# Attention scores moved from single fp32 matmuls to split float32r products on paired 64-row PE tiles, with new transposed q/k and exponential buffers

A Trainium2 kernel in Tile, reviewed for correctness before it was run.

## The reference

~~~python
import math
import jax, jax.numpy as jnp
from jax import lax
import numpy as np
D_MODEL = 1024
BATCH = 1
SEQ = 512
DEPTH = 2
N_MIXERS = 2
N_ATTN_LAYERS = (DEPTH + 1) // 2
N_GMLP_LAYERS = DEPTH // 2
D_FF = 2816
DIFF_HEADS = 8
DIFF_HEAD_DIM = D_MODEL // DIFF_HEADS // 2
DIFF_V_DIM = 2 * DIFF_HEAD_DIM
DIFF_QK_WIDTH = DIFF_HEADS * 2 * DIFF_HEAD_DIM
DIFF_V_WIDTH = DIFF_HEADS * DIFF_V_DIM
Q_BLOCK = 128
GMLP_HALF = 2 * D_MODEL
GMLP_GROUPS = 8
GMLP_CHUNK = 128
RMS_EPS = 1e-6
LN_EPS = 1e-5
kernel_name = "hybrid_diffattn_chunked_sgu_macaron"
def _rmsnorm(x, g):
    xf = x.astype(jnp.float32)
    y = xf * lax.rsqrt(jnp.mean(xf * xf, axis=-1, keepdims=True) + RMS_EPS)
    return (y * g.astype(jnp.float32)).astype(x.dtype)
def _layernorm(x, g, b):
    xf = x.astype(jnp.float32)
    mu = jnp.mean(xf, axis=-1, keepdims=True)
    xc = xf - mu
    var = jnp.mean(xc * xc, axis=-1, keepdims=True)
    y = xc * lax.rsqrt(var + LN_EPS) * g.astype(jnp.float32) + b.astype(jnp.float32)
    return y.astype(x.dtype)
def _swiglu_ffn(x, w_gate_up, w_down):
    g, u = jnp.split(x @ w_gate_up, 2, axis=-1)
    return (jax.nn.silu(g) * u) @ w_down
def _lambda_init(layer_idx):
    return 0.8 - 0.6 * math.exp(-0.3 * layer_idx)
def _diff_attention(h, w_in, w_out, q_norm, k_norm, lq1, lk1, lq2, lk2, subln, lam_init):
    B, S, _ = h.shape
    H, d, dv = DIFF_HEADS, DIFF_HEAD_DIM, DIFF_V_DIM
    q, k, v = jnp.split(h @ w_in, [DIFF_QK_WIDTH, 2 * DIFF_QK_WIDTH], axis=-1)
    q = _rmsnorm(q.reshape(B, S, H, 2, d), q_norm) * (d ** -0.5)
    k = _rmsnorm(k.reshape(B, S, H, 2, d), k_norm)
    v = v.reshape(B, S, H, dv)
    lam = (jnp.exp(jnp.sum(lq1.astype(jnp.float32) * lk1.astype(jnp.float32)))
           - jnp.exp(jnp.sum(lq2.astype(jnp.float32) * lk2.astype(jnp.float32)))
           + lam_init)
    outs = []
    for i in range(S // Q_BLOCK):
        L = (i + 1) * Q_BLOCK
        q_blk = q[:, i * Q_BLOCK:L]
        s = jnp.einsum('bqhcd,bkhcd->bhcqk', q_blk, k[:, :L]).astype(jnp.float32)
        qpos = i * Q_BLOCK + jnp.arange(Q_BLOCK)
        kpos = jnp.arange(L)
        mask = kpos[None, :] <= qpos[:, None]
        p = jax.nn.softmax(jnp.where(mask, s, -jnp.inf), axis=-1)
        a = (p[:, :, 0] - lam * p[:, :, 1]).astype(v.dtype)
        outs.append(jnp.einsum('bhqk,bkhe->bqhe', a, v[:, :L]))
    o = jnp.concatenate(outs, axis=1)
    o = _rmsnorm(o, subln) * (1.0 - lam_init)
    return o.reshape(B, S, DIFF_V_WIDTH) @ w_out
def _chunked_sgu(h, w_in, b_in, ln_g, ln_b, w_s, b_s, w_out, b_out):
    B, S, _ = h.shape
    z = jax.nn.gelu(h @ w_in + b_in, approximate=False)
    u, v = jnp.split(z, 2, axis=-1)
    v = _layernorm(v, ln_g, ln_b)
    nc = S // GMLP_CHUNK
    gc = GMLP_HALF // GMLP_GROUPS
    v = v.reshape(B, nc, GMLP_CHUNK, GMLP_GROUPS, gc)
    causal = jnp.tril(jnp.ones((GMLP_CHUNK, GMLP_CHUNK), dtype=bool))
    w = jnp.where(causal, w_s, 0.0)
    s = jnp.einsum('gts,bnsgc->bntgc', w, v) + jnp.transpose(b_s)[None, None, :, :, None]
    gated = u * s.reshape(B, S, GMLP_HALF)
    return gated @ w_out + b_out
def setup_inputs(seed: int = 0) -> dict:
    key = jax.random.key(seed)
    ks = jax.random.split(key, 32)
    f32 = jnp.float32
    nrm = lambda k, shape, scale: jax.random.normal(k, shape, f32) * scale
    gain = lambda k, shape: 1.0 + 0.02 * jax.random.normal(k, shape, f32)
    NA, NG = N_ATTN_LAYERS, N_GMLP_LAYERS
    return {
        "x": jax.random.normal(ks[0], (BATCH, SEQ, D_MODEL), f32),
        "ffn1_norm": gain(ks[1], (DEPTH, D_MODEL)),
        "ffn1_w_gate_up": nrm(ks[2], (DEPTH, D_MODEL, 2 * D_FF), D_MODEL ** -0.5),
        "ffn1_w_down": nrm(ks[3], (DEPTH, D_FF, D_MODEL), D_FF ** -0.5),
        "mix_norm": gain(ks[4], (DEPTH, D_MODEL)),
        "ffn2_norm": gain(ks[5], (DEPTH, D_MODEL)),
        "ffn2_w_gate_up": nrm(ks[6], (DEPTH, D_MODEL, 2 * D_FF), D_MODEL ** -0.5),
        "ffn2_w_down": nrm(ks[7], (DEPTH, D_FF, D_MODEL), D_FF ** -0.5),
        "attn_w_in": nrm(ks[8], (NA, D_MODEL, 2 * DIFF_QK_WIDTH + DIFF_V_WIDTH), D_MODEL ** -0.5),
        "attn_w_out": nrm(ks[9], (NA, DIFF_V_WIDTH, D_MODEL), DIFF_V_WIDTH ** -0.5),
        "attn_q_norm": gain(ks[10], (NA, DIFF_HEAD_DIM)),
        "attn_k_norm": gain(ks[11], (NA, DIFF_HEAD_DIM)),
        "attn_lambda_q1": nrm(ks[12], (NA, DIFF_HEAD_DIM), 0.1),
        "attn_lambda_k1": nrm(ks[13], (NA, DIFF_HEAD_DIM), 0.1),
        "attn_lambda_q2": nrm(ks[14], (NA, DIFF_HEAD_DIM), 0.1),
        "attn_lambda_k2": nrm(ks[15], (NA, DIFF_HEAD_DIM), 0.1),
        "attn_subln": gain(ks[16], (NA, DIFF_V_DIM)),
        "gmlp_w_in": nrm(ks[17], (NG, D_MODEL, 2 * GMLP_HALF), D_MODEL ** -0.5),
        "gmlp_b_in": nrm(ks[18], (NG, 2 * GMLP_HALF), 0.02),
        "gmlp_ln_g": gain(ks[19], (NG, GMLP_HALF)),
        "gmlp_ln_b": nrm(ks[20], (NG, GMLP_HALF), 0.02),
        "gmlp_w_s": nrm(ks[21], (NG, GMLP_GROUPS, GMLP_CHUNK, GMLP_CHUNK), 0.5 * GMLP_CHUNK ** -0.5),
        "gmlp_b_s": gain(ks[22], (NG, GMLP_GROUPS, GMLP_CHUNK)),
        "gmlp_w_out": nrm(ks[23], (NG, GMLP_HALF, D_MODEL), GMLP_HALF ** -0.5),
        "gmlp_b_out": nrm(ks[24], (NG, D_MODEL), 0.02),
    }
def reference(x, ffn1_norm, ffn1_w_gate_up, ffn1_w_down, mix_norm, ffn2_norm, ffn2_w_gate_up,
              ffn2_w_down, attn_w_in, attn_w_out, attn_q_norm, attn_k_norm, attn_lambda_q1,
              attn_lambda_k1, attn_lambda_q2, attn_lambda_k2, attn_subln, gmlp_w_in, gmlp_b_in,
              gmlp_ln_g, gmlp_ln_b, gmlp_w_s, gmlp_b_s, gmlp_w_out, gmlp_b_out):
    for i in range(DEPTH):
        x = x + 0.5 * _swiglu_ffn(_rmsnorm(x, ffn1_norm[i]), ffn1_w_gate_up[i], ffn1_w_down[i])
        h = _rmsnorm(x, mix_norm[i])
        j = i // N_MIXERS
        if i % N_MIXERS == 0:
            x = x + _diff_attention(h, attn_w_in[j], attn_w_out[j], attn_q_norm[j], attn_k_norm[j],
                                    attn_lambda_q1[j], attn_lambda_k1[j], attn_lambda_q2[j],
                                    attn_lambda_k2[j], attn_subln[j], _lambda_init(i))
        else:
            x = x + _chunked_sgu(h, gmlp_w_in[j], gmlp_b_in[j], gmlp_ln_g[j], gmlp_ln_b[j],
                                 gmlp_w_s[j], gmlp_b_s[j], gmlp_w_out[j], gmlp_b_out[j])
        x = x + 0.5 * _swiglu_ffn(_rmsnorm(x, ffn2_norm[i]), ffn2_w_gate_up[i], ffn2_w_down[i])
    return x
_first_inputs = setup_inputs
def setup_inputs(seed=0):
    import zlib
    import numpy as np
    out = dict(_first_inputs(seed))
    spreads = {}
    factors = {'ffn1_norm': 4.045,
     'ffn2_norm': 6.298,
     'attn_q_norm': 3.806,
     'attn_k_norm': 4.125,
     'attn_lambda_q2': 8.0,
     'attn_subln': 13.327,
     'gmlp_b_in': 5.564,
     'gmlp_ln_g': 64.0,
     'gmlp_ln_b': 64.0,
     'gmlp_b_s': 52.304,
     'gmlp_b_out': 34.592}
    for name, (base, spread) in spreads.items():
        noise = np.random.default_rng([zlib.crc32(name.encode()), seed]).standard_normal(out[name].shape)
        drawn = base * np.exp(spread * noise) if base else spread * noise
        out[name] = __import__('jax').numpy.asarray(drawn.astype(out[name].dtype))
    for name, factor in factors.items():
        out[name] = (out[name] * factor).astype(out[name].dtype)
    return out
_narrow_inputs = setup_inputs
def setup_inputs(seed=0):
    out = dict(_narrow_inputs(seed))
    wider = {'gmlp_ln_g': 8.78, 'gmlp_ln_b': 8.38, 'gmlp_b_s': 3.73, 'gmlp_b_out': 3.74}
    for name, times in wider.items():
        mean = out[name].mean()
        out[name] = (mean + times * (out[name] - mean)).astype(out[name].dtype)
    return out
_drawn_inputs = setup_inputs
def setup_inputs(seed=0):
    import zlib
    import numpy as np
    out = dict(_drawn_inputs(seed))
    spreads = {}
    factors = {}
    for name, (base, spread) in spreads.items():
        noise = np.random.default_rng([zlib.crc32(name.encode()), seed]).standard_normal(out[name].shape)
        drawn = base * np.exp(spread * noise) if base else spread * noise
        out[name] = __import__('jax').numpy.asarray(drawn.astype(out[name].dtype))
    for name, factor in factors.items():
        out[name] = (out[name] * factor).astype(out[name].dtype)
    return out
~~~

## The kernel before

This version passed the check below.

~~~python
import math
from contextlib import ExitStack
import concourse.bass as bass
import concourse.tile as tile
from concourse import mybir
from concourse.masks import make_identity
from concourse._compat import with_exitstack
F32 = mybir.dt.float32
F32R = mybir.dt.float32r
BF16 = mybir.dt.bfloat16
I32 = mybir.dt.int32
AF = mybir.ActivationFunctionType
ALU = mybir.AluOpType
AX = mybir.AxisListType
P = 128
S = 512
NT = S // P
D = 1024
KT = D // P
FF = 2816
FT = FF // P
FH = FT // 2
H = 8
HD = 64
G = 8
RMS_EPS = 1e-6
LN_EPS = 1e-5
LAM_INIT = 0.8 - 0.6 * math.exp(-0.3 * 0)
MASK = -1e30
RSQRT_MAGIC = float(0x5F3759DF)
C_GAIN = 0
C_BOUT = 48
C_SUBLN = 56
C_QN = 57
C_KN = 58
C_BU = 59
C_LAM = 75
N_SMALL = C_LAM + 4 * HD
DOWN_CUT = 6
O_BUFS = 4
U_BUFS = 4
QK_BUFS = 5
BANKS = {"pp": 4, "ps": 3, "po": 1}
HOP = 0.2
END = "end"
@with_exitstack
def kernel_body(
    ctx: ExitStack,
    tc: tile.TileContext,
    xT: bass.AP,
    small: bass.AP,
    gate_up: bass.AP,
    down: bass.AP,
    w_qk: bass.AP,
    w_v: bass.AP,
    w_ao: bass.AP,
    w_gv: bass.AP,
    w_gu: bass.AP,
    w_go: bass.AP,
    w_s: bass.AP,
    b_s: bass.AP,
    b_in: bass.AP,
    ln_g: bass.AP,
    ln_b: bass.AP,
    out: bass.AP,
):
    nc = tc.nc
    const = ctx.enter_context(tc.tile_pool(name="const", bufs=1))
    acts = ctx.enter_context(tc.tile_pool(name="acts", bufs=1))
    wraw = ctx.enter_context(tc.tile_pool(name="wraw", bufs=2))
    wsplit = ctx.enter_context(tc.tile_pool(name="wsplit", bufs=5))
    stat = ctx.enter_context(tc.tile_pool(name="stat", bufs=2))
    psum = ctx.enter_context(tc.tile_pool(name="psum", bufs=8, space=bass.MemoryType.PSUM))
    def bank(name, tag="ps"):
        return psum.tile([P, 512], F32, tag=tag, name=name, bufs=BANKS[tag])
    sm = const.tile([P, N_SMALL], F32, name="sm")
    x = [acts.tile([P, S], F32, name=f"x{k}") for k in range(KT)]
    xh = [acts.tile([P, S], F32R, name=f"xh{k}") for k in range(KT)]
    xl = [acts.tile([P, S], F32R, name=f"xl{k}") for k in range(KT)]
    ident = const.tile([P, P], F32, name="ident")
    make_identity(nc, ident)
    ident_b = const.tile([P, P], BF16, name="ident_b")
    make_identity(nc, ident_b)
    mask_b = const.tile([P, P], BF16, name="mask_b")
    nc.gpsimd.memset(mask_b, 0.0)
    nc.gpsimd.affine_select(
        out=mask_b, in_=mask_b, compare_op=ALU.is_ge, fill=MASK, base=0,
        pattern=[[-1, P]], channel_multiplier=1,
    )
    ones = const.tile([P, P], F32, name="ones")
    nc.vector.memset(ones, 1.0)
    ones_r = const.tile([P, P], F32R, name="ones_r")
    nc.scalar.activation(ones_r, ones, AF.Copy)
    def f32(ap):
        return ap.bitcast(F32)
    def load(src, n, name):
        raw = wraw.tile([P, 2048], F32, tag="raw", name=name)
        nc.sync.dma_start(raw[:, :n], src)
        return raw
    def split(raw, lo, n, name):
        wh = wsplit.tile([P, 1024], F32R, tag="wh", name=name + "h")
        wl = wsplit.tile([P, 1024], F32R, tag="wl", name=name + "l")
        nc.scalar.activation(wh[:, :n], raw[:, lo:lo + n], AF.Copy)
        nc.vector.tensor_tensor(wl[:, :n], raw[:, lo:lo + n], f32(wh[:, :n]), op=ALU.subtract)
        return wh, wl
    def mm3(ps, sh, sl, mh, ml, start, stop):
        nc.tensor.matmul(ps, sh, mh, start=start, stop=False)
        nc.tensor.matmul(ps, sh, ml, start=False, stop=False)
        nc.tensor.matmul(ps, sl, mh, start=False, stop=stop)
    def rsqrt(v, n, name):
        y = stat.tile([P, n], F32, tag=f"rs_y{n}", name=name + "y")
        t = stat.tile([P, n], F32, tag=f"rs_t{n}", name=name + "t")
        nc.vector.tensor_scalar(
            y.bitcast(I32), v.bitcast(I32), -0.5, RSQRT_MAGIC, op0=ALU.mult, op1=ALU.add
        )
        for _ in range(3):
            nc.vector.tensor_tensor(t, y, y, op=ALU.mult)
            nc.vector.scalar_tensor_tensor(t, t, -0.5, v, op0=ALU.mult, op1=ALU.mult)
            nc.vector.scalar_tensor_tensor(y, t, 1.5, y, op0=ALU.add, op1=ALU.mult)
        return y
    class Norm:
        def __init__(self, layer, kind, name):
            self.g0 = C_GAIN + (layer * 3 + kind) * KT
            self.name = name
            self.acc = stat.tile([P, S], F32, tag="sqacc", name=name + "acc", bufs=1)
        def add(self, k):
            self.halves(k)
            self.square(k)
        def halves(self, k):
            g = sm[:, self.g0 + k:self.g0 + k + 1]
            nc.scalar.activation(xh[k], x[k], AF.Copy, scale=g)
            nc.vector.scalar_tensor_tensor(xl[k], x[k], g, f32(xh[k]), op0=ALU.mult, op1=ALU.subtract)
        def square(self, k):
            if k == 0:
                nc.scalar.activation(self.acc, x[k], AF.Square)
            else:
                sq = stat.tile([P, S], F32, tag="sq", name=f"{self.name}sq{k}")
                nc.scalar.activation(sq, x[k], AF.Square)
                nc.vector.tensor_tensor(self.acc, self.acc, sq, op=ALU.add)
        def rstd(self):
            ps = bank(self.name + "ss", "po")
            for n in range(NT):
                nc.tensor.matmul(
                    ps[:, n:n + 1], self.acc[:, n * P:(n + 1) * P], ones[:, 0:1], start=True, stop=True
                )
            v = stat.tile([P, NT], F32, tag="rs_v4", name=self.name + "v")
            nc.vector.tensor_scalar(v, ps[:, :NT], 1.0 / D, RMS_EPS, op0=ALU.mult, op1=ALU.add)
            return rsqrt(v, NT, self.name)
        def rows(self, r):
            rh = stat.tile([P, NT], F32R, tag="rh", name=self.name + "rh")
            rl = stat.tile([P, NT], F32, tag="rl", name=self.name + "rl")
            nc.vector.tensor_scalar(rh, r, 1.0, None, op0=ALU.mult)
            nc.vector.tensor_tensor(rl, r, f32(rh), op=ALU.subtract)
            ps = bank(self.name + "rb", "po")
            for part, half in ((f32(rh), "h"), (rl, "l")):
                dg = stat.tile([P, NT, P], F32R, tag="sq", name=f"{self.name}dg{half}")
                nc.vector.tensor_tensor(
                    dg,
                    ident.unsqueeze(1).broadcast_to([P, NT, P]),
                    part.unsqueeze(2).broadcast_to([P, NT, P]),
                    op=ALU.mult,
                )
                nc.tensor.matmul(
                    ps, ones_r, dg.rearrange("p a b -> p (a b)"), start=(half == "h"), stop=(half == "l")
                )
            rb = stat.tile([P, S], F32, tag="rb", name=self.name + "rbs", bufs=1)
            nc.scalar.activation(rb, ps, AF.Copy)
            return rb
    def begin(norm):
        raw = wraw.tile([P, 2048], F32, tag="raw", name="w0")
        cuts = [(0, 1), (1, 2), (2, 4), (4, 6), (6, 8)]
        for a, b in cuts:
            for k in range(a, b):
                nc.sync.dma_start(x[k], xT[k])
            nc.sync.dma_start(raw[:, a * 256:b * 256], gate_up[0, 0][:, a * 256:b * 256])
        nc.sync.dma_start(sm[:, C_BOUT:], small[:, C_BOUT:])
        parts = [
            [wsplit.tile([P, 1024], F32R, tag=t, name=f"w0{q}{t}") for t in ("wh", "wl")] for q in range(2)
        ]
        for a, b in cuts:
            wh, wl = parts[a // 4]
            src, dst = raw[:, a * 256:b * 256], slice(a % 4 * 256, (a % 4 + b - a) * 256)
            norm.halves(a)
            nc.scalar.activation(wh[:, dst], src, AF.Copy)
            nc.vector.tensor_tensor(wl[:, dst], src, f32(wh[:, dst]), op=ALU.subtract)
            for k in range(a + 1, b):
                norm.halves(k)
        for k in range(KT):
            norm.square(k)
        return parts
    def ffn(layer, which, norm, nxt):
        f = layer * 2 + which
        nm = f"f{f}"
        with ExitStack() as c:
            hp = c.enter_context(tc.tile_pool(name=nm + "h", bufs=1, reuse_waits="tile"))
            tp = c.enter_context(tc.tile_pool(name=nm + "t", bufs=2, reuse_waits="tile"))
            def gated(j, jj, ps):
                gt = tp.tile([P, S], F32, tag="gt", name=f"{nm}g{j}")
                nc.vector.tensor_tensor(gt, ps[0], rb, op=ALU.mult)
                nc.scalar.activation(gt, gt, AF.Silu)
                ut = tp.tile([P, S], F32, tag="ut", name=f"{nm}u{j}")
                nc.vector.tensor_tensor(ut, ps[1], rb, op=ALU.mult)
                nc.vector.tensor_tensor(ut, ut, gt, op=ALU.mult)
                a = hp.tile([P, S], F32R, tag=f"hh{jj}", name=f"{nm}hh{j}")
                b = hp.tile([P, S], F32R, tag=f"hl{jj}", name=f"{nm}hl{j}")
                nc.scalar.activation(a, ut, AF.Copy)
                nc.vector.tensor_tensor(b, ut, f32(a), op=ALU.subtract)
                hh.append(a)
                hl.append(b)
            first = which == 0 and layer == 0
            rb = None
            for half in range(2):
                hh, hl, late = [], [], []
                for jj in range(FH):
                    j = half * FH + jj
                    if first and j == 0:
                        parts = begin(norm)
                    else:
                        raw = load(gate_up[f, j], 2 * D, f"{nm}gu{j}")
                        parts = [split(raw, q * D, D, f"{nm}w{j}{q}") for q in range(2)]
                    ps = [bank(f"{nm}p{j}{u}", "ps" if first and j == 1 else "pp") for u in range(2)]
                    for k in range(KT):
                        wh, wl = parts[k // 4]
                        for u in range(2):
                            c0 = slice((k % 4 * 2 + u) * P, (k % 4 * 2 + u + 1) * P)
                            mm3(ps[u], wh[:, c0], wl[:, c0], xh[k], xl[k], k == 0, k == KT - 1)
                        if rb is None and jj == first:
                            if k == 3:
                                r = norm.rstd()
                            elif k == KT - 1:
                                rb = norm.rows(r)
                    late.append((j, jj, ps))
                    if rb is not None:
                        for unit in late:
                            gated(*unit)
                        late = []
                for m in range(KT):
                    raw = load(down[f, half, m], FH * P, f"{nm}d{half}{m}")
                    parts = [
                        split(raw, 0, DOWN_CUT * P, f"{nm}dw{half}{m}a"),
                        split(raw, DOWN_CUT * P, (FH - DOWN_CUT) * P, f"{nm}dw{half}{m}b"),
                    ]
                    pt = bank(f"{nm}dp{half}{m}", "pp")
                    for k in range(FH):
                        wh, wl = parts[k // DOWN_CUT]
                        c0 = slice((k % DOWN_CUT) * P, (k % DOWN_CUT + 1) * P)
                        mm3(pt, wh[:, c0], wl[:, c0], hh[k], hl[k], k == 0, k == FH - 1)
                    nc.vector.scalar_tensor_tensor(x[m], pt, 0.5, x[m], op0=ALU.mult, op1=ALU.add)
                    if half == 1:
                        if nxt is not None:
                            nxt.add(m)
                        else:
                            nc.sync.dma_start(out[m], x[m])
    class Weights:
        def __init__(self, srcs):
            self.srcs, self.raws, self.parts, self.ready = srcs, {}, {}, {}
        def fetch(self, i):
            if i < len(self.srcs) and i not in self.raws:
                self.raws[i] = load(self.srcs[i][1], 2048, f"{self.srcs[i][0]}r")
        def use(self, p):
            for q in range(p, p + 3):
                if q < 2 * len(self.srcs) and q not in self.parts:
                    self.fetch(q // 2)
                    self.parts[q] = split(self.raws[q // 2], q % 2 * 1024, 1024, f"{self.srcs[q // 2][0]}s{q % 2}")
                    self.ready[q] = yield 0, [("A", 0.95), ("D", 1.14)], False
            self.fetch((p + 2) // 2 + 1)
            yield 0, [], self.ready[p]
    def interleave(tasks):
        done, state, sent, now = {}, {}, {}, 0.0
        clock = {"A": 0.0, "D": 0.0}
        todo = list(tasks)
        while todo:
            best, first = None, None
            for task in todo:
                name, after, gen = task
                if any(d.lstrip("<") not in done for d in after):
                    continue
                at = max([state.get(name, 0.0)] + [done[d] for d in after if d[0] != "<"])
                if at <= now:
                    best = task
                    break
                if first is None or at < first:
                    first = at
            if best is None:
                now = first
                continue
            name, after, gen = best
            try:
                products, chain, wait = gen.send(sent.get(name))
            except StopIteration:
                done[name] = max(now, state.get(name, 0.0))
                todo.remove(best)
                continue
            now += products
            t = now
            for e, d in chain:
                t = max(t + HOP, clock[e]) + d
                clock[e] = t
            sent[name] = t
            if wait == END:
                done[name] = t + HOP
                todo.remove(best)
            else:
                state[name] = t + HOP if wait is True else max(now, wait or 0.0)
    def project(weights, p, nm, norm, rr, taken):
        ps = [bank(f"{nm}p{n}", "pp") for n in range(NT)]
        def products(k, n):
            wh, wl = weights.parts[p + k // 2]
            c0, t0 = slice(k % 2 * 512, (k % 2 + 1) * 512), slice(n * P, (n + 1) * P)
            mm3(ps[n], xh[k][:, t0], xl[k][:, t0], wh[:, c0], wl[:, c0], k == 0, k == KT - 1)
        for k in range(KT - 2):
            if k % 2 == 0:
                yield from weights.use(p + k // 2)
            for n in range(NT):
                products(k, n)
                if n % 2 == 1:
                    yield 1.3, [], False
        if not rr:
            rr["r"] = norm.rstd()
        yield from weights.use(p + 3)
        for n in range(NT):
            products(KT - 2, n)
            products(KT - 1, n)
            yield 1.3, taken(n, ps[n]), False
    def attention(norm, nxt):
        with ExitStack() as c:
            a2 = c.enter_context(tc.tile_pool(name="a2", bufs=2, reuse_waits="tile"))
            kg = const.tile([P, 1], F32, name="kg")
            nc.vector.tensor_scalar(
                kg, sm[:, C_KN:C_KN + 1], sm[:, C_QN:C_QN + 1], HD ** -0.5, op0=ALU.mult, op1=ALU.mult
            )
            sg = const.tile([P, 1], F32, name="sg")
            nc.vector.tensor_scalar(sg, sm[:, C_SUBLN:C_SUBLN + 1], 1.0 - LAM_INIT, None, op0=ALU.mult)
            lq = sm[:, C_LAM:C_LAM + 4 * HD].rearrange("p (a b d) -> p a b d", a=2, b=2)
            lp = const.tile([P, 2, HD], F32, name="lp")
            nc.vector.tensor_tensor(lp, lq[:, :, 0, :], lq[:, :, 1, :], op=ALU.mult)
            ls = const.tile([P, 2], F32, name="ls")
            nc.vector.reduce_sum(ls, lp, axis=AX.X)
            nc.scalar.activation(ls, ls, AF.Exp)
            nlam = const.tile([P, 1], F32, name="nlam")
            nc.vector.tensor_tensor(nlam, ls[:, 1:2], ls[:, 0:1], op=ALU.subtract)
            nc.vector.tensor_scalar(nlam, nlam, -LAM_INIT, None, op0=ALU.add)
            order = [("qk", 0), ("v", 0), ("qk", 1), ("qk", 2), ("qk", 3), ("v", 1)] + [("w", hp) for hp in range(4)]
            srcs, where = [], {}
            for w, i in order:
                where[w, i] = 2 * len(srcs)
                if w == "w":
                    srcs.append((f"aw{i}", w_ao[i]))
                else:
                    srcs += [(f"a{w}{i}{t}", (w_qk if w == "qk" else w_v)[i, t]) for t in range(2)]
            weights = Weights(srcs)
            rr = {}
            qks, ssqs, kts, rqs, vts, ocs, sms, es, ats, ons, outs = {}, {}, {}, {}, {}, {}, {}, {}, {}, {}, {}
            def qk_block(hp):
                nm = f"qk{hp}"
                ssqs[hp] = stat.tile([P, NT, 8], F32, tag="ssq", name=nm + "ssq")
                def taken(n, ps):
                    sq = stat.tile([P, S], F32, tag="sq", name=f"{nm}sq{n}")
                    nc.scalar.activation(sq, ps, AF.Square)
                    qks[hp, n] = a2.tile([P, 512], F32, tag="qk", name=f"{nm}n{n}", bufs=QK_BUFS)
                    nc.scalar.activation(qks[hp, n], ps, AF.Copy)
                    nc.vector.reduce_sum(ssqs[hp][:, n, :], sq.rearrange("p (g d) -> p g d", d=HD), axis=AX.X)
                    return [("A", 1.0), ("D", 0.6)]
                yield from project(weights, where["qk", hp], nm, norm, rr, taken)
            def v_block(b):
                vts[b] = a2.tile([P, NT, 512], F32, tag="vt", name=f"vt{b}", bufs=2)
                def taken(n, ps):
                    nc.scalar.activation(vts[b][:, n, :], ps, AF.Copy, scale=rr["r"][:, n:n + 1])
                    return [("A", 0.6)]
                yield from project(weights, where["v", b], f"v{b}", norm, rr, taken)
            def qk_norm(hp):
                nm = f"qk{hp}"
                if "r2" not in rr:
                    r2 = rr["r2"] = const.tile([P, NT], F32, name="r2")
                    nc.vector.tensor_tensor(r2, rr["r"], rr["r"], op=ALU.mult)
                    nc.vector.tensor_scalar(r2, r2, 1.0 / HD, None, op0=ALU.mult)
                rs = stat.tile([P, NT, 8], F32, tag="rsv", name=nm + "rsv")
                nc.vector.tensor_tensor(
                    rs, ssqs[hp], rr["r2"].unsqueeze(2).broadcast_to([P, NT, 8]), op=ALU.mult
                )
                rsf = rs.rearrange("p a b -> p (a b)")
                nc.vector.tensor_scalar(rsf, rsf, RMS_EPS, None, op0=ALU.add)
                y = rsqrt(rsf, NT * 8, nm)
                rq = rqs[hp] = a2.tile([P, NT, 8], F32, tag="rq", name=nm + "rq", bufs=3)
                nc.vector.tensor_tensor(
                    rq, y.rearrange("p (a b) -> p a b", b=8),
                    rr["r"].unsqueeze(2).broadcast_to([P, NT, 8]), op=ALU.mult,
                )
                yield 0, [("D", 2.8)], True
                for n in range(NT):
                    kk = qks[hp, n][:, 256:512].rearrange("p (g d) -> p g d", d=HD)
                    nc.vector.tensor_tensor(
                        kk, kk, rq[:, n, 4:8].unsqueeze(2).broadcast_to([P, 4, HD]), op=ALU.mult
                    )
                yield 0, [("D", 1.3)], END
            def qk_turn(hp):
                nm = f"qk{hp}"
                kts[hp] = {}
                for j in (0, 2, 1, 3):
                    pt = bank(f"{nm}t{j}")
                    for n in range(NT):
                        nc.tensor.transpose(pt[:, n * P:(n + 1) * P], qks[hp, n][:, j * P:(j + 1) * P], ident)
                    st = a2.tile([P, S], F32, tag=f"qkT{j}", name=f"{nm}T{j}", bufs=2)
                    if j < 2:
                        nc.scalar.activation(st, pt, AF.Copy)
                    else:
                        nc.scalar.activation(st, pt, AF.Copy, scale=kg)
                    kts[hp][j] = st
                    yield 0.44, [("A", 0.57)], END if j == 3 else False
            def scores(h, i):
                hp, hh, nm = h // 2, h % 2, f"a{h}"
                qT, kT, rq = kts[hp][hh], kts[hp][2 + hh], rqs[hp]
                if i == 0:
                    sms[h] = stat.tile([P, 2, NT], F32, tag="sums", name=nm + "sums", bufs=4)
                sums = sms[h]
                L = (i + 1) * P
                ee = []
                for cc in range(2):
                    c0 = slice(cc * HD, (cc + 1) * HD)
                    ps = bank(f"{nm}s{i}{cc}")
                    nc.tensor.matmul(ps[:, :L], qT[c0, i * P:L], kT[c0, :L], start=True, stop=False)
                    nc.tensor.matmul(ps[:, i * P:L], ident_b, mask_b, start=False, stop=True)
                    mx = stat.tile([P, 2], F32, tag="mx", name=f"{nm}m{i}{cc}", bufs=8)
                    nc.vector.reduce_max(mx[:, 0:1], ps[:, :L], axis=AX.X)
                    sc = rq[:, i, hh * 2 + cc:hh * 2 + cc + 1]
                    nc.vector.tensor_scalar(mx[:, 1:2], mx[:, 0:1], sc, -1.0, op0=ALU.mult, op1=ALU.mult)
                    e = a2.tile([P, L], F32, tag=f"e{cc}{i}", name=f"{nm}e{i}{cc}", bufs=2 - cc)
                    nc.scalar.activation(
                        e, ps[:, :L], AF.Exp, bias=mx[:, 1:2], scale=sc, accum_out=sums[:, cc, i:i + 1]
                    )
                    ee.append(e)
                cf = stat.tile([P, 1], F32, tag="cf", name=f"{nm}cf{i}", bufs=8)
                nc.vector.reciprocal(cf, sums[:, 1, i:i + 1])
                nc.vector.tensor_scalar(cf, cf, sums[:, 0, i:i + 1], nlam, op0=ALU.mult, op1=ALU.mult)
                nc.vector.scalar_tensor_tensor(ee[0], ee[1], cf, ee[0], op0=ALU.mult, op1=ALU.add)
                es[h, i] = ee[0]
                yield (
                    0.44 * (i + 1) + 0.12,
                    [("D", 0.7 + 0.27 * i), ("A", 0.86 + 0.22 * i), ("D", 0.4), ("D", 0.25 + 0.13 * i)], END,
                )
            def turn(h, i):
                nm, L = f"a{h}", (i + 1) * P
                e = es.pop((h, i))
                pt = bank(f"{nm}at{i}")
                for j in range(i + 1):
                    nc.tensor.transpose(pt[:, j * P:(j + 1) * P], e[:, j * P:(j + 1) * P], ident)
                at = a2.tile([P, L], F32, tag=f"at{i}", name=f"{nm}atT{i}", bufs=1)
                nc.scalar.activation(at, pt[:, :L], AF.Copy)
                ats[h, i] = at
                yield 0.11 * (i + 1), [("A", 0.25 + 0.09 * i)], END
            def values(h, i):
                at = ats.pop((h, i))
                if i == 0:
                    ocs[h] = bank(f"a{h}o", "po")
                for j in range(i + 1):
                    nc.tensor.matmul(
                        ocs[h][:, i * P:(i + 1) * P], at[:, j * P:(j + 1) * P],
                        vts[h // 4][:, j, h % 4 * P:(h % 4 + 1) * P],
                        start=(j == 0), stop=(j == i),
                    )
                yield 0.22 * (i + 1), [], END
            def head_norm(h):
                nm, sums = f"a{h}", sms.pop(h)
                oc = a2.tile([P, S], F32, tag="on", name=nm + "on", bufs=2)
                nc.scalar.activation(oc, ocs.pop(h), AF.Copy)
                sq = stat.tile([P, S], F32, tag="sq", name=nm + "sq")
                nc.scalar.activation(sq, oc, AF.Square)
                ss = stat.tile([P, NT], F32, tag="oss", name=nm + "ss")
                nc.vector.reduce_sum(ss, sq.rearrange("p (n e) -> p n e", e=P), axis=AX.X)
                yield 0, [("A", 1.0), ("D", 0.6)], True
                r0 = stat.tile([P, NT], F32, tag="or0", name=nm + "r0")
                nc.vector.reciprocal(r0, sums[:, 0, :])
                v = stat.tile([P, NT], F32, tag="ov", name=nm + "v")
                nc.vector.tensor_tensor(v, ss, r0, op=ALU.mult)
                nc.vector.tensor_tensor(v, v, r0, op=ALU.mult)
                nc.vector.tensor_scalar(v, v, 1.0 / P, RMS_EPS, op0=ALU.mult, op1=ALU.add)
                y = rsqrt(v, NT, nm)
                nc.vector.tensor_tensor(y, y, r0, op=ALU.mult)
                on = oc.rearrange("p (n e) -> p n e", e=P)
                nc.vector.tensor_tensor(on, on, y.unsqueeze(2).broadcast_to([P, NT, P]), op=ALU.mult)
                ons[h] = on
                yield 0, [("D", 3.4)], END
            def head_turn(h):
                nm, on = f"a{h}", ons.pop(h)
                pt = bank(nm + "ot")
                for n in range(NT):
                    nc.tensor.transpose(pt[:, n * P:(n + 1) * P], on[:, n, :], ident)
                oh = a2.tile([P, S], F32R, tag="oh", name=nm + "oh", bufs=O_BUFS)
                ol = a2.tile([P, S], F32R, tag="ol", name=nm + "ol", bufs=O_BUFS)
                nc.scalar.activation(oh, pt, AF.Copy, scale=sg)
                nc.vector.scalar_tensor_tensor(ol, pt, sg, f32(oh), op0=ALU.mult, op1=ALU.subtract)
                outs[h] = (oh, ol)
                yield 0.44, [("A", 0.57), ("D", 0.66)], END
            def out_part(hp):
                last = order[-1] == ("w", hp)
                for m in range(KT):
                    p = where["w", hp] + m // 4
                    if m % 4 == 0:
                        yield from weights.use(p)
                    wh, wl = weights.parts[p]
                    pt = bank(f"aop{hp}{m}", "pp")
                    for k in range(2):
                        c0 = slice((m % 4 * 2 + k) * P, (m % 4 * 2 + k + 1) * P)
                        oh, ol = outs[hp * 2 + k]
                        mm3(pt, wh[:, c0], wl[:, c0], oh, ol, k == 0, k == 1)
                    nc.vector.tensor_tensor(x[m], pt, x[m], op=ALU.add)
                    if last:
                        nxt.add(m)
                        yield 1.3, [("D", 0.6), ("A", 1.1), ("D", 1.3)], False
                    else:
                        yield 1.3, [("D", 0.6)], False
            tasks = []
            for hp in range(4):
                after = [f"z{hp}"] + ([f"<s{h}.3" for h in (2 * hp - 4, 2 * hp - 3)] if hp >= 2 else [])
                tasks.append((f"t{hp}", after, qk_turn(hp)))
                tasks.append((f"z{hp}", [f"qk{hp}"], qk_norm(hp)))
                for h in (2 * hp, 2 * hp + 1):
                    for i in range(NT):
                        q = h * NT + i
                        at = lambda d: [f"{(q - d) // NT}.{(q - d) % NT}"] if q >= d else []
                        tasks.append((f"p{h}.{i}", [f"e{h}.{i}", f"v{h // 4}"] + [f"<p{t}" for t in at(1)]
                                      + ([f"<n{h - 1}"] if h >= 1 else []), values(h, i)))
                        tasks.append((f"e{h}.{i}", [f"s{h}.{i}"] + [f"<p{t}" for t in at(NT)]
                                      + [f"<e{t}" for t in at(1)], turn(h, i)))
                        tasks.append((f"s{h}.{i}", [f"t{hp}"] + [f"<e{t}" for t in at(2 * NT)]
                                      + [f"<s{t}" for t in at(1)], scores(h, i)))
                    tasks.append((f"n{h}", [f"p{h}.3"], head_norm(h)))
                    tasks.append((f"o{h}", [f"n{h}"] + ([f"w{(h - O_BUFS) // 2}"] if h >= O_BUFS else []),
                                  head_turn(h)))
            prev = []
            for w, i in order:
                if w == "w":
                    tasks.append((f"w{i}", [f"o{2 * i}", f"o{2 * i + 1}"] + prev, out_part(i)))
                else:
                    tasks.append((f"{w}{i}", prev, qk_block(i) if w == "qk" else v_block(i)))
                prev = [f"{w}{i}"]
            interleave(tasks)
    def gmlp(norm, nxt):
        with ExitStack() as c:
            ap = c.enter_context(tc.tile_pool(name="gp", bufs=1, reuse_waits="tile"))
            a2 = c.enter_context(tc.tile_pool(name="g2", bufs=2, reuse_waits="tile"))
            wT = ap.tile([P, G, P], F32, name="wT")
            nc.sync.dma_start(wT, w_s)
            nc.gpsimd.affine_select(
                out=wT, in_=wT, compare_op=ALU.is_ge, fill=0.0, base=0,
                pattern=[[0, G], [1, P]], channel_multiplier=-1,
            )
            bs = ap.tile([P, G, P], F32, name="bs")
            nc.sync.dma_start(bs, b_s.unsqueeze(0).broadcast_to([P, G, P]))
            v32 = [ap.tile([P, 2 * D], F32, name=f"gv{n}") for n in range(NT)]
            st = ap.tile([P, NT, 4, 6], F32, name="lnst")
            mv = ap.tile([P, NT, 2], F32, name="lnmv")
            order = [("v", b) for b in range(4)] + [("u", c) for c in range(8)]
            order += [("w", 0)] + [("u", c) for c in range(8, 12)] + [("w", 1)]
            order += [("u", c) for c in range(12, 16)] + [("w", 2), ("w", 3)]
            srcs, where, pieces = [], {}, 0
            for w, b in order:
                where[w, b] = pieces
                if w == "u":
                    pieces += 1
                    if b % 2 == 0:
                        srcs.append((f"gu{b}", w_gu[b // 2]))
                else:
                    pieces += 4
                    srcs += [(f"g{w}{b}{t}", (w_gv if w == "v" else w_go)[b, t]) for t in range(2)]
            weights = Weights(srcs)
            rr, us, gts = {}, {}, {}
            def row(src, b, tag):
                t = a2.tile([P, 512], F32, tag=tag, name=f"{tag}{b}", bufs=1)
                nc.sync.dma_start(t, src[:, b * 512:(b + 1) * 512].broadcast_to([P, 512]))
                return t
            def v_block(b):
                br = row(b_in, 4 + b, "bin")
                def taken(n, ps):
                    z = v32[n][:, b * 512:(b + 1) * 512]
                    nc.vector.scalar_tensor_tensor(z, ps, rr["r"][:, n:n + 1], br, op0=ALU.mult, op1=ALU.add)
                    nc.scalar.activation(z, z, AF.Gelu)
                    nc.vector.bn_stats(st[:, n, b, :], z)
                    return [("D", 0.66), ("A", 0.5), ("D", 0.6)]
                yield from project(weights, where["v", b], f"gv{b}", norm, rr, taken)
            def u_tile(c):
                if "rb" not in rr:
                    rr["rb"] = norm.rows(rr["r"])
                yield from weights.use(where["u", c])
                wh, wl = weights.parts[where["u", c]]
                ps = bank(f"gup{c}", "pp")
                for k in range(KT):
                    c0 = slice(k * P, (k + 1) * P)
                    mm3(ps, wh[:, c0], wl[:, c0], xh[k], xl[k], k == 0, k == KT - 1)
                    if k % 2 == 1 and k < KT - 1:
                        yield 1.3, [], False
                ut = us[c] = a2.tile([P, S], F32, tag="gut", name=f"gut{c}", bufs=U_BUFS)
                nc.vector.tensor_tensor(ut, ps, rr["rb"], op=ALU.mult)
                nc.scalar.activation(ut, ut, AF.Gelu, bias=sm[:, C_BU + c:C_BU + c + 1])
                yield 1.3, [("D", 0.6), ("A", 0.6)], END
            def layer_norm():
                for n in range(NT):
                    nc.vector.bn_aggr(mv[:, n, :], st[:, n].rearrange("p a b -> p (a b)"))
                v = stat.tile([P, NT], F32, tag="rs_v4", name="lnv")
                nc.vector.tensor_scalar(v, mv[:, :, 1], LN_EPS, None, op0=ALU.add)
                rr["y"] = rsqrt(v, NT, "ln")
                yield 0, [("D", 4.0)], END
            def affine(b):
                gr, lr = row(ln_g, b, "lng"), row(ln_b, b, "lnb")
                for n in range(NT):
                    vv = v32[n][:, b * 512:(b + 1) * 512]
                    nc.vector.scalar_tensor_tensor(vv, vv, mv[:, n, 0:1], gr, op0=ALU.subtract, op1=ALU.mult)
                    nc.vector.scalar_tensor_tensor(vv, vv, rr["y"][:, n:n + 1], lr, op0=ALU.mult, op1=ALU.add)
                    yield 0, [("D", 1.3)], END if n == NT - 1 else True
            def mix(c):
                b, j, g = c // 4, c % 4, c // 2
                if j == 0:
                    gts[b] = (
                        a2.tile([P, 4, S], F32R, tag="gh", name=f"gh{b}"),
                        a2.tile([P, 4, S], F32R, tag="gl", name=f"gl{b}"),
                    )
                gh, gl = (t[:, j, :] for t in gts[b])
                ps = bank(f"gs{c}")
                for n in range(NT):
                    nc.tensor.matmul(
                        ps[:, n * P:(n + 1) * P], v32[n][:, c * P:(c + 1) * P], wT[:, g, :], start=True, stop=True
                    )
                ut = us.pop(c)
                t = a2.tile([P, S], F32, tag="gst", name=f"gst{c}", bufs=1)
                nc.vector.tensor_tensor(
                    t.rearrange("p (n t) -> p n t", t=P), ps.rearrange("p (n t) -> p n t", t=P),
                    bs[:, g, :].unsqueeze(1).broadcast_to([P, NT, P]), op=ALU.add,
                )
                nc.vector.tensor_tensor(ut, ut, t, op=ALU.mult)
                nc.scalar.activation(gh, ut, AF.Copy)
                nc.vector.tensor_tensor(gl, ut, f32(gh), op=ALU.subtract)
                yield 0.87, [("D", 1.2), ("A", 0.5), ("D", 0.6)], END
            def out_part(b):
                gh, gl = gts[b]
                for m in range(KT):
                    p = where["w", b] + m // 2
                    if m % 2 == 0:
                        yield from weights.use(p)
                    wh, wl = weights.parts[p]
                    pt = bank(f"gop{b}{m}", "pp")
                    for k in range(4):
                        c0 = slice((m % 2 * 4 + k) * P, (m % 2 * 4 + k + 1) * P)
                        mm3(pt, wh[:, c0], wl[:, c0], gh[:, k, :], gl[:, k, :], k == 0, k == 3)
                    if b == 0:
                        nc.vector.scalar_tensor_tensor(
                            x[m], pt, sm[:, C_BOUT + m:C_BOUT + m + 1], x[m], op0=ALU.add, op1=ALU.add
                        )
                    else:
                        nc.vector.tensor_tensor(x[m], pt, x[m], op=ALU.add)
                    if b == 3:
                        nxt.add(m)
                        yield 2.6, [("D", 0.6), ("A", 1.1), ("D", 1.3)], False
                    else:
                        yield 2.6, [("D", 0.6)], False
            tasks = []
            for c in range(16):
                b = c // 4
                tasks.append((f"m{c}", [f"u{c}", f"f{b}"] + ([f"w{b - 2}"] if b >= 2 else []), mix(c)))
                if c % 4 == 3:
                    tasks.append((f"f{b}", ["ln"] + ([f"<m{4 * b - 1}"] if b else []), affine(b)))
            tasks.append(("ln", ["v3"], layer_norm()))
            prev = []
            for w, b in order:
                after = [f"m{c}" for c in range(4 * b, 4 * b + 4)] if w == "w" else []
                if w == "u" and b >= U_BUFS:
                    after = [f"<m{b - U_BUFS}"]
                tasks.append((f"{w}{b}", prev + after, {"v": v_block, "u": u_tile, "w": out_part}[w](b)))
                prev = [f"<{w}{b}"]
            interleave(tasks)
    nc.sync.dma_start(sm[:, :C_BOUT], small[:, :C_BOUT])
    n0 = Norm(0, 0, "n0")
    n1 = Norm(0, 1, "n1")
    ffn(0, 0, n0, n1)
    n2 = Norm(0, 2, "n2")
    attention(n1, n2)
    n3 = Norm(1, 0, "n3")
    ffn(0, 1, n2, n3)
    n4 = Norm(1, 1, "n4")
    ffn(1, 0, n3, n4)
    n5 = Norm(1, 2, "n5")
    gmlp(n4, n5)
    ffn(1, 1, n5, None)
def _layout(i):
    import numpy as np
    f = {k: np.asarray(v) for k, v in i.items()}
    a = {}
    a["xT"] = f["x"][0].T.reshape(KT, P, S)
    gains = np.stack([f["ffn1_norm"], f["mix_norm"], f["ffn2_norm"]], 1)
    cols = [gains.reshape(6 * KT, P).T, f["gmlp_b_out"][0].reshape(KT, P).T, f["attn_subln"][0][:, None]]
    for n in ("attn_q_norm", "attn_k_norm"):
        cols.append(np.concatenate([f[n][0], f[n][0]])[:, None])
    cols.append(f["gmlp_b_in"][0, :2 * D].reshape(16, P).T)
    lam = np.concatenate([f["attn_lambda_" + n][0] for n in ("q1", "k1", "q2", "k2")])
    cols.append(np.broadcast_to(lam, (P, 4 * HD)))
    a["small"] = np.concatenate(cols, 1)
    gu = np.stack([f["ffn1_w_gate_up"], f["ffn2_w_gate_up"]], 1).reshape(4, KT, P, 2, FT, P)
    a["gate_up"] = gu.transpose(0, 4, 2, 1, 3, 5).reshape(4, FT, P, 2 * D)
    dn = np.stack([f["ffn1_w_down"], f["ffn2_w_down"]], 1).reshape(4, 2, FH, P, KT, P)
    a["down"] = dn.transpose(0, 1, 4, 3, 2, 5).reshape(4, 2, KT, P, FH * P)
    def moving(w):
        k, n = w.shape
        w = w.reshape(2, 4, P, n // 512, 512)
        return w.transpose(3, 0, 2, 1, 4).reshape(n // 512, 2, P, 2048)
    w = f["attn_w_in"][0]
    qk = np.stack([w[:, :D].reshape(D, 4, 256), w[:, D:2 * D].reshape(D, 4, 256)], 2)
    a["w_qk"] = moving(qk.reshape(D, 2 * D))
    a["w_v"] = moving(w[:, 2 * D:])
    wo = f["attn_w_out"][0].reshape(4, 2, P, KT, P)
    a["w_ao"] = wo.transpose(0, 2, 3, 1, 4).reshape(4, P, 2048)
    w = f["gmlp_w_in"][0]
    a["w_gv"] = moving(w[:, 2 * D:])
    a["w_gu"] = w[:, :2 * D].reshape(KT, P, 4, 2, 2, P).transpose(2, 3, 1, 4, 0, 5).reshape(8, P, 2048)
    wg = f["gmlp_w_out"][0].reshape(4, 4, P, 2, 4, P)
    a["w_go"] = wg.transpose(0, 3, 2, 4, 1, 5).reshape(4, 2, P, 2048)
    a["w_s"] = f["gmlp_w_s"][0].transpose(2, 0, 1)
    a["b_s"] = f["gmlp_b_s"][0]
    a["b_in"] = f["gmlp_b_in"]
    a["ln_g"] = f["gmlp_ln_g"]
    a["ln_b"] = f["gmlp_ln_b"]
    return {k: np.ascontiguousarray(v) for k, v in a.items()}
_INS = [
    "xT", "small", "gate_up", "down", "w_qk", "w_v", "w_ao", "w_gv", "w_gu", "w_go", "w_s", "b_s",
    "b_in", "ln_g", "ln_b",
]
def kernel(**inputs):
    import numpy as np
    import concourse.bacc as _bacc
    import concourse.tile as _tile
    from concourse import mybir as _mybir
    from concourse.bass_utils import run_bass_kernel_spmd as _run
    laid = _layout(inputs)
    nc = _bacc.Bacc("TRN2", target_bir_lowering=False, num_devices=1)
    arrays, args = {}, []
    for name in _INS:
        a = laid[name]
        arrays[f"in_{name}_dram"] = a
        args.append(nc.dram_tensor(f"in_{name}_dram", a.shape, _mybir.dt.from_np(a.dtype), kind="ExternalInput").ap())
    args.append(nc.dram_tensor("out_dram", (KT, P, S), F32, kind="ExternalOutput").ap())
    with _tile.TileContext(nc) as tc:
        kernel_body(tc, *args)
    r = _run(nc, [arrays], core_ids=[0])
    got = r.results[0]["out_dram"]
    return np.ascontiguousarray(got.reshape(D, S).T)[None]
~~~

## The change

The q·k scores were large fp32 matmuls in attention. The change keeps the transposed q and k as float32r high and low parts and forms each score from three float32r products. The two components of a head are interleaved on the two 64-row halves of the PE array, each into its own PSUM bank. The causal mask is split into two 64-row halves so that the tiling stays the same throughout. The extra SBUF is paid for by sharing three slots per q/k tag and one common tag for the second component's exponentials.

~~~diff
--- before.py
+++ after.py
@@ -399,33 +399,50 @@
                 for j in (0, 2, 1, 3):
                     pt = bank(f"{nm}t{j}")
                     for n in range(NT):
                         nc.tensor.transpose(pt[:, n * P:(n + 1) * P], qks[hp, n][:, j * P:(j + 1) * P], ident)
-                    st = a2.tile([P, S], F32, tag=f"qkT{j}", name=f"{nm}T{j}", bufs=2)
+                    th = a2.tile([P, S], F32R, tag="qk"[j // 2] + "Th", name=f"{nm}Th{j}", bufs=3)
+                    tl = a2.tile([P, S], F32R, tag="qk"[j // 2] + "Tl", name=f"{nm}Tl{j}", bufs=3)
                     if j < 2:
-                        nc.scalar.activation(st, pt, AF.Copy)
+                        nc.scalar.activation(th, pt, AF.Copy)
+                        nc.vector.tensor_tensor(tl, pt, f32(th), op=ALU.subtract)
                     else:
-                        nc.scalar.activation(st, pt, AF.Copy, scale=kg)
-                    kts[hp][j] = st
-                    yield 0.44, [("A", 0.57)], END if j == 3 else False
+                        nc.scalar.activation(th, pt, AF.Copy, scale=kg)
+                        nc.vector.scalar_tensor_tensor(tl, pt, kg, f32(th), op0=ALU.mult, op1=ALU.subtract)
+                    kts[hp][j] = (th, tl)
+                    yield 0.44, [("A", 0.57), ("D", 0.69)], END if j == 3 else False
             def scores(h, i):
                 hp, hh, nm = h // 2, h % 2, f"a{h}"
                 qT, kT, rq = kts[hp][hh], kts[hp][2 + hh], rqs[hp]
                 if i == 0:
                     sms[h] = stat.tile([P, 2, NT], F32, tag="sums", name=nm + "sums", bufs=4)
                 sums = sms[h]
                 L = (i + 1) * P
                 ee = []
+                pss = [bank(f"{nm}s{i}{cc}") for cc in range(2)]
+                rows = [slice(cc * HD, (cc + 1) * HD) for cc in range(2)]
+                for a, b in ((0, 0), (0, 1), (1, 0)):
+                    for cc in range(2):
+                        c0 = rows[cc]
+                        nc.tensor.matmul(
+                            pss[cc][:, :L], qT[a][c0, i * P:L], kT[b][c0, :L], start=(a + b == 0), stop=False
+                        )
+                for half in range(2):
+                    for cc in range(2):
+                        c0 = rows[cc ^ half]
+                        nc.tensor.matmul(
+                            pss[cc][:, i * P:L], ident_b[c0, :], mask_b[c0, :], start=False, stop=(half == 1)
+                        )
                 for cc in range(2):
-                    c0 = slice(cc * HD, (cc + 1) * HD)
-                    ps = bank(f"{nm}s{i}{cc}")
-                    nc.tensor.matmul(ps[:, :L], qT[c0, i * P:L], kT[c0, :L], start=True, stop=False)
-                    nc.tensor.matmul(ps[:, i * P:L], ident_b, mask_b, start=False, stop=True)
+                    ps = pss[cc]
                     mx = stat.tile([P, 2], F32, tag="mx", name=f"{nm}m{i}{cc}", bufs=8)
                     nc.vector.reduce_max(mx[:, 0:1], ps[:, :L], axis=AX.X)
                     sc = rq[:, i, hh * 2 + cc:hh * 2 + cc + 1]
                     nc.vector.tensor_scalar(mx[:, 1:2], mx[:, 0:1], sc, -1.0, op0=ALU.mult, op1=ALU.mult)
-                    e = a2.tile([P, L], F32, tag=f"e{cc}{i}", name=f"{nm}e{i}{cc}", bufs=2 - cc)
+                    if cc == 0:
+                        e = a2.tile([P, L], F32, tag=f"e{i}", name=f"{nm}e{i}{cc}", bufs=2)
+                    else:
+                        e = a2.tile([P, S], F32, tag="e", name=f"{nm}e{i}{cc}", bufs=2)[:, :L]
                     nc.scalar.activation(
                         e, ps[:, :L], AF.Exp, bias=mx[:, 1:2], scale=sc, accum_out=sums[:, cc, i:i + 1]
                     )
                     ee.append(e)
@@ -434,9 +451,9 @@
                 nc.vector.tensor_scalar(cf, cf, sums[:, 0, i:i + 1], nlam, op0=ALU.mult, op1=ALU.mult)
                 nc.vector.scalar_tensor_tensor(ee[0], ee[1], cf, ee[0], op0=ALU.mult, op1=ALU.add)
                 es[h, i] = ee[0]
                 yield (
-                    0.44 * (i + 1) + 0.12,
+                    0.17 * (i + 1) + 0.16,
                     [("D", 0.7 + 0.27 * i), ("A", 0.86 + 0.22 * i), ("D", 0.4), ("D", 0.25 + 0.13 * i)], END,
                 )
             def turn(h, i):
                 nm, L = f"a{h}", (i + 1) * P
~~~

## The check

The check is the build for the chip, then a run in the instruction-level simulator with its race detector on. The run must end, and the outputs must be finite and agree with the reference within bounds. The ways it can end:

A. it passes
B. a data race: two accesses to the same memory (SBUF, PSUM or DRAM) that nothing orders, a PSUM bank conflict among them
C. a semaphore race: a wait that different increments can meet, or an increment or clear that is not ordered with a wait and can change what the wait sees
D. deadlock or hang: instructions wait on each other for ever, whether the build finds the cycle, the simulator stops, or the run times out
E. NaN or inf turns up in an output or on the way
F. wrong values: finite, but they differ from the reference by more than the check allows
G. a read of memory that was never written or still holds another tile's data, or an access out of bounds
H. the build refuses the kernel: no space, an operand or instruction that the hardware rules do not allow, or a check of the builder such as low-precision accumulation
I. the chip stops the program with an error

## The review, before the run

**SBUF space.** Sizes are bytes per partition, padded to 32.
- Const is 4064, acts 49152, wraw 16384, wsplit 40960 and stat about 10368. The base is 120928.
- Attention now holds qk 10240, vt 16384, rq 384, q/k halves 12 × 2048 = 24576, `e{i}` 10240, `e` 4096, `at` 5120, `on` 4096 and oh/ol 16384. That is 91520.
- The total is 212448 against about 208 KiB, so about 400 bytes remain.
- The unchanged gmlp phase already needs about 211456 and builds. The build fails only if hidden overhead lies between about 400 and about 1400 bytes.

**Slots of `qTh`, `qTl`, `kTh`, `kTl` (bufs=3).** Each head pair writes two tiles per tag. The second (`j` = 1 or 3) takes the slot of the previous pair's first head, so `t{hp}` waits for every `scores(2hp-2, i)`. The listed dependency is only `<s{h}.3` for `2hp-4` and `2hp-3`, so the emission order decides whether the rest also come earlier in code.
- t1: `s0.0` to `s1.3` wait only on `t0` and on each other. They are emitted near model time 35–42, and qk1 ends past 70.
- t2: `s2.*` waits on `t1` and on `e0.*`, which was emitted long before. `t2` waits on `z2`, which follows a 20.8-unit qk2 block. `s2.*` also stands earlier in the task list.
- t3: `s4.*` follows `t2`, with `e2.*` already emitted. The qk3 block and `z3` come later.

In code order the slots therefore suffice, and no cycle arises. This code order rests on timing rather than a stated edge.

**PSUM slots.** `pss` holds two of three `ps` banks, and both are released by reads inside the same `scores` body. Every earlier `ps` tile is also released by earlier code.

**Row tiles and banks.** This is the place that deserves the least trust.
- The score products put rows 0–63 in bank A and rows 64–127 in bank B.
- The mask order is row0→A, row1→B, row1→A, row0→B, from `rows[cc ^ half]`. Neighbours on different row tiles always use different banks.
- The third mask product shares its row tile with the second, so it must follow it. By then the equally long first product into A has streamed. The same argument covers B.
- The Trainium skill's PSUM page says different row tiles must not write one bank at once, and its PSUM and TensorE pages say matmuls start and complete in program order. The order used respects both. A detector that ignored PE program order could still object.

**Accumulation.** `start=(a + b == 0)` covers `[:, :L]` once per bank. Later products and both mask halves add, and `stop` is on the last. `ident_b[c0].T @ mask_b[c0]` summed over both halves equals the full mask.

**Engine ordering.** `tl` reads `f32(th)`, so DVE follows ACT on the same PSUM bank. `reduce_max` and `Exp` read a bank after its last matmul while PE finishes the other bank.

**Operands.** Both matmul operands are F32R tiles written as F32R. The `tl` instructions have one PSUM input and mirror `head_turn`. The old code already used 64-row slices at partition 64, in fp32. Float32r with K=64 is new here, but M is the full 128.

**Exponential buffers.** Tag `e` is distinct from `e0` to `e3` and lives only inside `scores`. The `[:, :L]` written is the slice read. `e{i}` with bufs=2 still matches `<e` at distance 8.

**Numerics.** Dropping low·low matches `mm3`, which already serves the large matmuls. Scores of several tens carry errors near 1e-5. `kg` scales both the high and the low part.

**Unwritten reads.** Every `th` and `tl` is written over its full `[P, S]`.

Chances: A 73%, B 8%, C 1%, D 5%, E 1%, F 3%, G 1%, H 7%, I 1%.

Forecast: A

## The result

The version failed with a data race.

~~~text
PsumBankConflict: PSUM bank conflict (core 0): PE WRITE(a0s00_2839) and the earlier PE WRITE(a0s00_2839) both use PSUM bank 4, partitions 0-31, and nothing orders them: the earlier instruction is PE instruction #1768 and engine PE is only synchronized with PE instructions through #1738. PSUM collision: two Tensor Engine matmuls from different row tiles (stationary operands at SBUF partitions 0 and 64, tiling mode 64x128) write the same PSUM bank quadrant (partitions 0-127 and 0-127) without ordering. The PE array runs different row tiles of one tiling mode concurrently; on trn2 this is NRT error 1004 (PSUM_COLLISION) at 4 or more fp32 columns per matmul and silently wrong sums at 1-2 columns. Order the two with a semaphore wait, or put them on different banks. (neuron-cc's scheduler fences such pairs, in a pass concourse does not run; Tile serializes the accesses to each PSUM bank.)
Prior Instruction I-2847 :  PE Matmult wait:S[Pool_49]>=6 out=[dt.float32@a0s00_2839_set:[[512, 128], [1, 128]]] in=[dt.bfloat16@mask_b_108_set:[[128, 64], [1, 128]], dt.bfloat16@ident_b_103_set:[[128, 64], [1, 128]]] start_tensor_calc=False stop_tensor_calc=False tile_size=(64, 128) tile_position=(0, 0) ldweights=False 
Current Instruction I-2849 :  PE Matmult out=[dt.float32@a0s00_2839_set:[[512, 128], [1, 128]]] in=[dt.bfloat16@mask_b_108_set+8192:[[128, 64], [1, 128]], dt.bfloat16@ident_b_103_set+8192:[[128, 64], [1, 128]]] start_tensor_calc=False stop_tensor_calc=True tile_size=(64, 128) tile_position=(64, 0) ldweights=False  update:S[PE_49]+=15
~~~

## The repair

A later version passed the same check. Against the failing version:

~~~diff
--- before.py
+++ after.py
@@ -426,12 +426,8 @@
                         nc.tensor.matmul(
                             pss[cc][:, :L], qT[a][c0, i * P:L], kT[b][c0, :L], start=(a + b == 0), stop=False
                         )
-                for half in range(2):
-                    for cc in range(2):
-                        c0 = rows[cc ^ half]
-                        nc.tensor.matmul(
-                            pss[cc][:, i * P:L], ident_b[c0, :], mask_b[c0, :], start=False, stop=(half == 1)
-                        )
+                for cc in range(2):
+                    nc.tensor.matmul(pss[cc][:, i * P:L], ident_b, mask_b, start=False, stop=True)
                 for cc in range(2):
                     ps = pss[cc]
                     mx = stat.tile([P, 2], F32, tag="mx", name=f"{nm}m{i}{cc}", bufs=8)
~~~

## Why

The fault is in the mask loop of `scores`:

`c0 = rows[cc ^ half]`
`pss[cc][:, i * P:L], ident_b[c0, :], mask_b[c0, :], start=False, stop=(half == 1)`

The bank is chosen by `cc`, but the rows are chosen by `cc ^ half`. Each bank is therefore written once from rows 0–63 and once from rows 64–127. In issue order the four mask matmuls are:

| half | cc | bank | rows |
|---|---|---|---|
| 0 | 0 | `pss[0]` | 0–63 |
| 0 | 1 | `pss[1]` | 64–127 |
| 1 | 0 | `pss[0]` | 64–127 |
| 1 | 1 | `pss[1]` | 0–63 |

The tool's pair is the first and third rows of this table. The tensor name `a0s00` comes from `f"{nm}s{i}{cc}"` with `nm = f"a{h}"`, so h = 0, i = 0, cc = 0. The earlier instruction, I-2847, reads `mask_b` and `ident_b` at `tile_position=(0, 0)` with `stop_tensor_calc=False`, which is half 0. The current one, I-2849, reads both at offset +8192 with `tile_position=(64, 0)` and `stop_tensor_calc=True`, which is half 1. Both have tile size 64x128 and write the same 128 columns of the bank.

I-2849 is printed with no wait. PE is synchronized with its own instructions only through #1738, and the earlier write is #1768. No instruction of another engine must run between the two matmuls, so nothing in the code forces a wait there. The only separation is program order on PE and one matmul into the other bank. The checker does not accept that as ordering between row tiles of one tiling mode, which it says run concurrently.

The fourth mask matmul stands in the same relation to the second in `pss[1]`. The printed message does not name that pair.

The six score products do not conflict among themselves. They use `rows[cc]` with `pss[cc]`, so one row tile serves each bank until the half 1 mask matmuls. The repair keeps them unchanged and passes.

The repair replaces the four half-height mask matmuls with one per bank:

`nc.tensor.matmul(pss[cc][:, i * P:L], ident_b, mask_b, start=False, stop=True)`

Each is a single matmul over all 128 rows, so within one `scores` call neither bank now receives writes from both 64-row tiles. This removes the reported pair instead of hiding it. The sum is the same, because the two halves of `ident_b.T @ mask_b` add up to the full product. It is also the form of the version before the change, where a 64-row score product was followed by a full mask matmul in the same bank, and that version passed.

The float32r halves `th` and `tl`, the three-slot tags, the shared `e` tag and the new time estimates have nothing to do with the fault. All stay in the repaired version.

Two things are not settled. The message says Tile serializes the accesses to each PSUM bank, yet I-2849 carries no wait; the printed text does not explain this. A semaphore wait between the halves, or separate banks for them, would follow the tool's own advice, but neither was run.

## On a chip

The Trainium skill's page "PSUM — Partial Sum Buffer" reports that writes from different row tiles of one tiling mode into one bank and quadrant raise error 1004 at four or more fp32 columns per matmul; these have 128. That makes the arrangement a real hazard and not just a checker rule. Whether these two matmuls, with one other matmul issued between them, would actually overlap on silicon is not shown.

## The review in hindsight

The review found the right place, called it the one that "deserves the least trust", and wrote out the mask order correctly. It then chose A and gave B 8%.

The step that went wrong is "The order used respects both." It took matmuls starting and completing in program order as enough to order two row tiles that write one bank. The rule it cited leaves that ordering to software, and the code supplies none: between the half 0 and half 1 writes to `pss[cc]` there is only another PE matmul.

The argument that "the equally long first product into A has streamed" is an estimate of timing. Streaming the moving operand is also not the same as having finished the PSUM writes. The review's own sentence, "A detector that ignored PE program order could still object", comes near the result: the checker does not accept that order between row tiles of one tiling mode.

Before any run, one question would have shown the fault: does any bank receive matmuls from both row tiles without a wait on a semaphore between them? `pss[cc]` with `rows[cc ^ half]` puts both row tiles on both banks, and the code asks for no wait between them.

The SBUF, slot and operand checks held: the kernel built and reached simulation, and the repaired version passed with those lines unchanged.

## What to carry to other kernels

When matmuls are cut to fewer than 128 rows, list each PSUM bank with the start partition of every stationary operand that writes it. If two row tiles of one tiling mode meet in one bank and quadrant, put a semaphore wait or an explicit drain between them, or use separate banks or one full-height matmul. Program order on PE, or a matmul to another bank in between, did not count as ordering between row tiles of one tiling mode in this check.
